# A change to a kernel

A Trainium2 kernel in raw Bass. Each change is traced through the code before it is run; then its result is given, and at the end why.

## The inputs

From the reference program:

~~~python
D_MODEL = 1024
BATCH = 1
SEQ = 1024
DEPTH = 1
DEC_BATCH = 1
DEC_SEQ = 512
PAST_LEN = 128
MLA_HEADS = 4
MLA_NOPE = 128
MLA_ROPE = 64
MLA_VDIM = 128
MLA_Q_LORA = 256
MLA_KV_LORA = 128
MLA_WIDTH = MLA_HEADS * MLA_VDIM
MLA_SCALE = (MLA_NOPE + MLA_ROPE) ** -0.5
ROPE_BASE = 10000.0
Q_BLOCK = 128
POOL_WINDOWS = (2, 4, 8, 16)
POOL_GROUPS = len(POOL_WINDOWS)
POOL_WIDTH = D_MODEL // 4
POOL_GROUP_DIM = POOL_WIDTH // POOL_GROUPS
GLA_HEADS = 4
GLA_WIDTH = D_MODEL // 4
GLA_KEY = GLA_WIDTH // 2
GLA_DK = GLA_KEY // GLA_HEADS
GLA_DV = GLA_WIDTH // GLA_HEADS
GLA_GATE_RANK = 16
GLA_GATE_NORM = 16.0
GLA_CHUNK = 64
MIX_WIDTH = MLA_WIDTH + POOL_WIDTH + GLA_WIDTH
NORM_EPS = 1e-6
IN_SIZES = (MLA_Q_LORA, MLA_KV_LORA, MLA_ROPE, MLA_WIDTH,
            POOL_WIDTH, POOL_WIDTH,
            GLA_KEY, GLA_KEY, GLA_WIDTH, GLA_GATE_RANK, GLA_GATE_RANK, GLA_WIDTH)
IN_COLS = sum(IN_SIZES)
IN_SPLITS = tuple(int(v) for v in np.cumsum(IN_SIZES)[:-1])
def setup_inputs(seed: int = 0) -> dict:
    key = jax.random.key(seed)
    ks = jax.random.split(key, 20)
    f32 = jnp.float32
    def nrm(k, shape, fan_in):
        return jax.random.normal(k, shape, f32) * (fan_in ** -0.5)
    def gain(k, shape):
        return 1.0 + 0.02 * jax.random.normal(k, shape, f32)
    return {
        "x_prompt": jax.random.normal(ks[0], (BATCH, SEQ, D_MODEL), f32),
        "x_sample": jax.random.normal(ks[1], (DEC_BATCH, DEC_SEQ, D_MODEL), f32),
        "norm_g": gain(ks[2], (DEPTH, D_MODEL)),
        "w_in": nrm(ks[3], (DEPTH, D_MODEL, IN_COLS), D_MODEL),
        "q_norm_g": gain(ks[4], (DEPTH, MLA_Q_LORA)),
        "w_uq": nrm(ks[5], (DEPTH, MLA_Q_LORA, MLA_HEADS * (MLA_NOPE + MLA_ROPE)), MLA_Q_LORA),
        "kv_norm_g": gain(ks[6], (DEPTH, MLA_KV_LORA)),
        "w_ukv": nrm(ks[7], (DEPTH, MLA_KV_LORA, MLA_HEADS * (MLA_NOPE + MLA_VDIM)), MLA_KV_LORA),
        "w_pool": nrm(ks[8], (DEPTH, POOL_GROUPS, POOL_GROUP_DIM, POOL_GROUP_DIM), POOL_GROUP_DIM),
        "pool_scale": gain(ks[9], (DEPTH, POOL_WIDTH)),
        "gk_up_fwd": nrm(ks[10], (DEPTH, GLA_GATE_RANK, GLA_KEY), GLA_GATE_RANK),
        "gk_bias_fwd": 0.1 * jax.random.normal(ks[11], (DEPTH, GLA_KEY), f32),
        "gk_up_bwd": nrm(ks[12], (DEPTH, GLA_GATE_RANK, GLA_KEY), GLA_GATE_RANK),
        "gk_bias_bwd": 0.1 * jax.random.normal(ks[13], (DEPTH, GLA_KEY), f32),
        "gla_norm_g": gain(ks[14], (DEPTH, GLA_DV)),
        "w_out": nrm(ks[15], (DEPTH, MIX_WIDTH, D_MODEL), MIX_WIDTH),
        "final_norm_g": gain(ks[16], (D_MODEL,)),
    }
def setup_inputs(seed=0):
    import zlib
    import numpy as np
    out = dict(_drawn_inputs(seed))
    spreads = {}
    factors = {'norm_g': 4.099,
     'q_norm_g': 34.569,
     'kv_norm_g': 31.957,
     'pool_scale': 85.51,
     'gk_up_fwd': 2.953,
     'gk_bias_fwd': 34.724,
     'gk_up_bwd': 2.968,
     'gk_bias_bwd': 35.704,
     'gla_norm_g': 200.0,
     'final_norm_g': 23.486}
    for name, (base, spread) in spreads.items():
        noise = np.random.default_rng([zlib.crc32(name.encode()), seed]).standard_normal(out[name].shape)
        drawn = base * np.exp(spread * noise) if base else spread * noise
        out[name] = __import__('jax').numpy.asarray(drawn.astype(out[name].dtype))
    for name, factor in factors.items():
        out[name] = (out[name] * factor).astype(out[name].dtype)
    return out
~~~

## The kernel

This version passes the check below. Parts that the changes do not touch are left out, as marked.

~~~python
from contextlib import ExitStack
import concourse.bass as bass
from concourse import mybir
F32 = mybir.dt.float32
F32R = mybir.dt.float32r
ALU = mybir.AluOpType
ACT = mybir.ActivationFunctionType
AX_X = mybir.AxisListType.X
P = 128
D_MODEL = 1024
SEQS = ((0, 1024), (1024, 512))
NT = 1536
TILES = NT // P
KT = D_MODEL // P
# ... lines 15 to 21 stand in the diff
Z_TILES = Z_PLAIN + Z_GATES
CHUNK = 64
CHUNKS = NT // CHUNK
FWD, BWD = 0, 1
HEADS = 4
GATE_RANK = 16
def rows_of(t):
    return bass.ds(t * P, P)
Z_AT = 0
AFTER_Z = Z_PLAIN * NT * 4
# ... lines 32 to 36 left out
class Region:
    def __init__(self, nc, at, end=SBUF_BYTES):
        self.nc, self.at, self.end = nc, at, end
        self.base = -(-nc.sbuf_base // 64) * 64
    def __call__(self, name, shape, dtype=F32):
        size = 4
        for n in shape[1:]:
            size *= n
        at, self.at = self.at, self.at + -(-size // 32) * 32
        assert self.at <= self.end, (name, self.at, self.end)
        return self.nc.alloc_sbuf_tensor_at(name, shape, dtype, offset=self.base + at)
def product(nc, out, a_hi, a_lo, b_hi, b_lo, first=True, last=True):
    nc.tensor.matmul(out, a_hi, b_hi, start=first, stop=False)
    nc.tensor.matmul(out, a_hi, b_lo, start=False, stop=False)
    return nc.tensor.matmul(out, a_lo, b_hi, start=False, stop=last)
X_SLOTS = 4
# ... lines 53 to 61 stand in the diff
BLOCKS = Z_TILES * TB
# ... lines 63 to 68 left out
DK, DV = 32, 64
ENDS = tuple(t0 // CHUNK for t0, _ in SEQS), tuple((t0 + n) // CHUNK - 1 for t0, n in SEQS)
# ... lines 71 to 74 left out
UNIT_CHUNKS = UNIT // CHUNK
# ... lines 76 to 82 stand in the diff
    with ExitStack() as mem:
        sem = cx.semaphore
        sb = Region(nc, AFTER_Z + 2 * H_BYTES, SUMS_AT)
        w_first = sb("z_w_raw", [P, D_MODEL])
        w_hi = sb("z_w_hi", [P, 2, D_MODEL], F32R)
# ... lines 88 to 94 stand in the diff
        pool_edge = sb("z_pool_edge", [P, 2, 2, POOL_PAD])
        pool_mean = sb("z_pool_mean", [P, 2])
# ... lines 97 to 99 left out
        decay = sb("g_decay", [P, 2, CHUNKS])
# ... lines 101 to 109 left out
        q_states = over_lr("g_q_states", [P, 2, HEADS, P])
# ... lines 111 to 116 left out
        g_row = norm("n_g_row", [P, D_MODEL])
# ... lines 118 to 138 stand in the diff
        half_set = sem("n_half_set")
# ... lines 140 to 147 left out
        gate_stored = [sem(f"z_gate_stored{s}") for s in range(2)]
# ... lines 149 to 151 left out
        z_emptied = sem("z_emptied")
        k_rope_stored = sem("z_k_rope_stored")
        early_loaded = sem("z_early_loaded")
        masks_loaded = sem("g_masks_loaded")
        keep_set = sem("z_keep_set")
# ... lines 157 to 162 stand in the diff
        pool_out = sem("g_pool_out")
# ... lines 164 to 166 left out
        v_taken = sem("g_v_taken")
        decay_ready = sem("g_decay_ready")
        k_expo = sem("g_k_expo")
        k_exp_done = sem("g_k_exp_done")
        k_scaled = sem("g_k_scaled")
# ... lines 172 to 179 stand in the diff
        ends_expo = sem("g_ends_expo")
# ... lines 181 to 200 left out
        EARLY_CONSTS, MASKS = 8, 1
# ... lines 202 to 223 left out
        def _(sp):
# ... lines 225 to 228 left out
            def load_w(o):
# ... lines 230 to 240 stand in the diff
            sp.dma_start(ident[:, :], dram["ident"]).then_inc(ident_loaded, 16)
# ... lines 242 to 250 left out
            sp.dma_start(pool_mean[:, :], dram["pool_mean"]).then_inc(early_loaded, 16)
            sp.dma_start(head_ones[:, :], dram["head_ones"]).then_inc(early_loaded, 16)
            sp.dma_start(gla_gain[:, :], dram["gla_gain"]).then_inc(early_loaded, 16)
            sp.dma_start(w_pool[:, :, :], dram["w_pool"]).then_inc(early_loaded, 16)
            sp.dma_start(pool_scale[:, :], dram["pool_scale"]).then_inc(early_loaded, 16)
            load_w(2)
            sp.wait_ge(z_emptied, 5)
# ... lines 258 to 271 stand in the diff
            for s in range(2):
                sp.wait_ge(gate_stored[s], 16 * Z_GATES * TB // 2)
        @block.scalar
        def _(act):
# ... lines 276 to 287 left out
            def split_hi(o):
# ... lines 289 to 291 left out
                nc.scalar.activation(w_hi[:, o % 2, :], raw_of(o)[:, :], ACT.Copy).then_inc(w_hi_ready, 1)
            def empty(i):
# ... lines 294 to 297 left out
                if FIRST_GATE_AT <= o < FIRST_GATE_AT + Z_GATES:
# ... lines 299 to 318 stand in the diff
                act.wait_ge(log_step, 6)
                nc.scalar.activation(decay[:, FWD, :], sums[FWD][:, :, CHUNK], ACT.Exp, scale=GATE_SCALE)\
                  .then_inc(decay_ready, 1)
                nc.scalar.activation(decay[:, BWD, :], sums[BWD][:, ::-1, CHUNK], ACT.Exp, scale=GATE_SCALE)\
                  .then_inc(decay_ready, 1)
            def decay_keys(n):
# ... lines 325 to 331 left out
                else:
                    source = sums[BWD][:, chunks, :CHUNK]
                nc.scalar.activation(k_decayed[:, n % 2, :].rearrange("p (c t) -> p c t", t=CHUNK), source,
# ... lines 335 to 343 stand in the diff
                nc.scalar.activation(values[:, :, 2 * n * P:2 * (n + 1) * P].rearrange("p a (n e) -> p a n e", n=2),
                                     psum[:, 4 + n % 2, :].rearrange("p (n a e) -> p a n e", n=2, a=2),
                                     ACT.Copy).then_inc(v_taken, 1)
            def take_pool(b):
                t = slice(b * BLK, (b + 1) * BLK)
                act.wait_ge(pool_mm, b + 1)
                for m in range(2):
                    nc.scalar.activation(z[:, Z_U + m, t], psum[:, 2 + m, :], ACT.Copy, scale=pool_scale[:, m:m + 1])\
# ... lines 352 to 375 stand in the diff
                    act.wait_ge(q_expo, GROUPS * u + g + 1)
                    nc.scalar.activation(q_level[s][:, group(g), :], q_level[s][:, group(g), :], ACT.Exp, scale=GATE_SCALE)\
                      .then_inc(q_exp_done, 1)
                    act.wait_ge(key_expo, GROUPS * u + g + 1)
                    nc.scalar.activation(k_level[s][:, group(g), :], k_level[s][:, group(g), :], ACT.Exp, scale=GATE_SCALE)\
                      .then_inc(key_exp_done, 1)
            def end_exponentials(u):
                s, chunks = u % 2, slice(u * UNIT_CHUNKS, (u + 1) * UNIT_CHUNKS)
                act.wait_ge(ends_expo, u + 1)
                nc.scalar.activation(q_ends[:, s, 0, :].rearrange("p (c t) -> p c t", t=CHUNK), sums[FWD][:, chunks, 1:],
                                     ACT.Exp, scale=GATE_SCALE).then_inc(ends_exp_done, 1)
                nc.scalar.activation(q_ends[:, s, 1, :], q_ends[:, s, 1, :], ACT.Exp, scale=GATE_SCALE)\
                  .then_inc(ends_exp_done, 1)
            def spread_states(t):
                act.wait_ge(ends_ready, t // 2 + 1)
                if t == 0:
                    act.wait_ge(states_cleared, 1)
                else:
                    act.wait_ge(o_mm, t)
                for head in range(HEADS):
                    rows = slice(DK * head, DK * (head + 1))
                    nc.scalar.activation(q_states[rows, :, head, :], q_ends[rows, (t // 2) % 2, :, (t % 2) * P:(t % 2 + 1) * P],
                                         ACT.Copy).then_inc(q_states_ready, 1)
# ... lines 399 to 436 left out
            def follow(p):
# ... lines 438 to 445 left out
                if at == 2:
# ... lines 447 to 452 left out
                    if t % 2 == 1 and t // 2 + 2 < UNITS:
                        exponentials(t // 2 + 2)
            for i in range(EARLY, BLOCKS):
# ... lines 456 to 506 stand in the diff
            def invert_root(n):
                pool.wait_ge(squares_done, n + 1)
                nc.gpsimd.tensor_tensor(rstd[:, n:n + 1], mean_sq[:, n:n + 1], eps[:, :], ALU.add).then_inc(eps_added, 1)
# ... lines 510 to 512 left out
            def split_lo(o):
                pool.wait_ge(w_hi_ready, o + 1)
                nc.gpsimd.tensor_tensor(w_lo[:, o % 2, :], raw_of(o)[:, :], w_hi[:, o % 2, :].bitcast(F32),
                                        ALU.subtract).then_inc(w_lo_ready, 1)
            def weight_decayed(n):
                pool.wait_ge(k_exp_done, n + 1)
                t = slice((n % TB) * BLK, (n % TB + 1) * BLK)
                nc.gpsimd.tensor_tensor(k_decayed[:, n % 2, :], k_decayed[:, n % 2, :], k[:, t], ALU.mult)\
                  .then_inc(k_scaled, 1)
            def key_exponents(u):
# ... lines 523 to 529 stand in the diff
                    for n in range(IN_GROUP * g, IN_GROUP * (g + 1)):
                        h = SPLITS[n]
                        nc.gpsimd.tensor_tensor(to(k_level[u % 2], n, h, 0), bound(sums[FWD], u, h),
                                                part(sums[FWD], u, h, 0, 1), ALU.subtract)
                        ins = nc.gpsimd.tensor_tensor(to(k_level[u % 2], n, h, 1), part(sums[BWD], u, h, 1, 0),
                                                      bound(sums[BWD], u, h), ALU.subtract)
                    ins.then_inc(key_expo, 1)
# ... lines 537 to 542 left out
            def invert_stats(b):
                pool.wait_ge(stats_taken, b + 1)
                nc.gpsimd.tensor_scalar(stats[:, :], stats[:, :], EPS, None, ALU.add).then_inc(stats_eps, 1)
                pool.wait_ge(stats_eps, b + 1)
                nc.gpsimd.tensor_tensor(stats[:, :], stats[:, :], minus_half[:, :].broadcast_to([P, 16]),
                                        ALU.pow).then_inc(stats_ready, 1)
# ... lines 549 to 551 left out
            for n in range(TILES):
                invert_root(n)
                if n in (4, 5):
                    split_lo(n - 4)
# ... lines 556 to 563 stand in the diff
            weight_decayed(2)
            weight_decayed(3)
            split_lo(7)
# ... lines 567 to 569 left out
            pool.wait_ge(k_mm, 2 * TB)
            pool.wait_ge(masks_loaded, 16)
            nc.gpsimd.memset(q_states[:, :, :, :], 0.0).then_inc(states_cleared, 1)
            weight_keys(0)
            split_lo(8)
# ... lines 575 to 588 stand in the diff
            def normalise(n):
                dve.wait_ge(rstd_ready, n + 1)
                nc.vector.scalar_tensor_tensor(out=x_norm[:, n % 2, :], in0=x_in[:, n % X_SLOTS, :],
                                               scalar=rstd[:, n:n + 1], in1=g_row[:, :],
                                               op0=ALU.mult, op1=ALU.mult).then_inc(norm_ready, 1)
            def take_lo(n):
                for half in range(2):
                    dve.wait_ge(hi_ready, 2 * n + half + 1)
                    at = (slice(None), slice(4 * half, 4 * half + 4), slice(n * P, (n + 1) * P))
# ... lines 598 to 604 left out
            def add_up_gates(d):
# ... lines 606 to 612 left out
                dve.wait_ge(log_step, 3 * d + 2)
                dve.wait_ge(keep_set, KEEP_STEPS)
                nc.vector.tensor_tensor_scan(flat, scan_keep[:, :], flat, 0.0, ALU.mult, ALU.add).then_inc(log_step, 1)
            def key_decays(n):
                chunks = slice(n * BLOCK_CHUNKS, (n + 1) * BLOCK_CHUNKS)
                if n >= 2:
                    dve.wait_ge(k_mm, n - 1)
# ... lines 620 to 661 stand in the diff
                if u >= 2:
                    dve.wait_ge(attn_mm, 2 * u - 2)
                for g in range(GROUPS):
                    for n in range(IN_GROUP * g, IN_GROUP * (g + 1)):
                        h = SPLITS[n]
                        nc.vector.tensor_tensor(to(q_level[u % 2], n, h, 1), part(sums[FWD], u, h, 1, 1),
                                                bound(sums[FWD], u, h), ALU.subtract)
                        ins = nc.vector.tensor_tensor(to(q_level[u % 2], n, h, 0), bound(sums[BWD], u, h),
# ... lines 670 to 677 stand in the diff
                        out=q_level[u % 2][:, group(g), :], in0=q_level[u % 2][:, group(g), :], scalar=0.5,
                        in1=q[:, unit_tokens(u)].unsqueeze(1).broadcast_to([P, IN_GROUP, UNIT]),
                        op0=ALU.mult, op1=ALU.mult).then_inc(q_ready, 1)
            def end_exponents(u):
# ... lines 682 to 686 left out
                nc.vector.tensor_tensor(q_ends[:, s, 1, :].rearrange("p (c t) -> p c t", t=CHUNK),
                                        sums[BWD][:, chunks, CHUNK:].broadcast_to([P, UNIT_CHUNKS, CHUNK]),
                                        sums[BWD][:, chunks, :CHUNK], ALU.subtract).then_inc(ends_expo, 1)
            def weight_ends(u):
                s = u % 2
                dve.wait_ge(ends_exp_done, 2 * u + 2)
                nc.vector.scalar_tensor_tensor(
                    out=q_ends[:, s, :, :], in0=q_ends[:, s, :, :], scalar=0.5,
# ... lines 695 to 703 stand in the diff
# ... lines 704 to 722 left out
# ... lines 723 to 743 stand in the diff
# ... lines 744 to 754 left out
        def _(pe):
# ... lines 756 to 778 left out
            def make_gates(n):
                d, tb = n // TB, n % TB
                rows = slice(4 * GATE_RANK, 6 * GATE_RANK)
                if n == 0:
                    pe.wait_ge(early_loaded, 16 * EARLY_CONSTS)
                    pe.wait_ge(z_emptied, 5)
# ... lines 785 to 787 left out
# ... lines 788 to 795 stand in the diff
                    t = (2 * n + a // 2) * P
                    mm = nc.tensor.transpose(psum[:, 4 + n % 2, a * P:(a + 1) * P], z[:, Z_V + a % 2, t:t + P], ident[:, :])
                mm.then_inc(v_mm, 1)
            def turn_keys(n):
                pe.wait_ge(k_scaled, n + 1)
                if n < 2:
                    pe.wait_ge(biased, 2 * TB)
                else:
                    pe.wait_ge(k_taken, n - 1)
                for a in range(4):
                    mm = nc.tensor.transpose(psum[:, 6 + n % 2, a * P:(a + 1) * P], k_decayed[:, n % 2, a * P:(a + 1) * P],
                                             ident[:, :])
                mm.then_inc(k_mm, 1)
            def pool_heads(b):
                if b == 0:
                    pe.wait_ge(pool_step, POOL_STEPS)
                    pe.wait_ge(z_emptied, EARLY)
                else:
                    pe.wait_ge(pool_out, 2 * b)
                for m in range(2):
                    mm = nc.tensor.matmul(psum[:, 2 + m, :], w_pool[:, m, :], z[:, Z_U + m, b * BLK:(b + 1) * BLK],
                                          start=True, stop=True)
                mm.then_inc(pool_mm, 1)
# ... lines 819 to 828 stand in the diff
                    for head in range(HEADS):
                        cols = slice(DK * head, DK * (head + 1))
                        for half in range(2):
# ... lines 832 to 845 stand in the diff
# ... lines 846 to 850 left out
                for n in range(LEVELS):
                    for head in range(HEADS):
                        rows = slice(DK * head, DK * (head + 1))
# ... lines 854 to 863 left out
            def output(t):
                b = t // 4
# ... lines 866 to 872 stand in the diff
                for half in range(2):
                    c = 2 * t + half
                    first = True
                    for d in range(2):
                        if c in ENDS[d]:
                            continue
                        at = c - 1 if d == FWD else CHUNKS - 2 - c
# ... lines 880 to 886 stand in the diff
                    cols = slice((head // 2) * 256 + (t % 4) * CHUNK, (head // 2) * 256 + (t % 4 + 1) * CHUNK)
                    for half in range(2):
                        rows = slice(CHUNK * half, CHUNK * (half + 1))
# ... lines 890 to 910 left out
            def mixing(i, half):
                if half == 0:
# ... lines 913 to 915 left out
# ... lines 916 to 964 stand in the diff
# ... lines 965 to 984 left out
HALF_ROPE = ROPE // 2
MLA_SCALE = (NOPE + ROPE) ** -0.5
def phase_mla_prepare(nc, cx, dram, rope_dram, k_rope_dram, z, psum, ident, keep):
    with ExitStack() as mem:
        sem = cx.semaphore
        sb = Region(nc, keep.next_at)
# ... lines 991 to 1003 left out
        squares = [Region(nc, keep.w_q_at)("p_squares0", [P, NT])] + \
# ... lines 1005 to 1020 left out
        pool_step = sem("p_pool_step")
# ... lines 1022 to 1188 left out
        def _(pe):
# ... lines 1190 to 1228 left out
                                         ident[:, :])
# ... lines 1230 to 1236 stand in the diff
        self.cq_lo = high("mla_cq_lo", [P, 2, NT], F32R)
        self.w_q_at = high.at
# ... lines 1239 to 1247 left out
        self.q_scale = high("mla_q_scale", [P, TILES])
# ... lines 1249 to 1255 stand in the diff
        self.share_row = latents("a_share_row", [P, 2, PAIR])
        self.gate_first = latents("o_gate_first", [P, KT, P])
SEQ_TILES = tuple((t0 // P, n // P) for t0, n in SEQS)
QUERY_TILES = [(f + n, f, count) for f, count in SEQ_TILES for n in range(count)]
STEPS = HEADS * TILES
# ... lines 1261 to 1266 left out
    count, tile_end, query_end = 0, {}, {}
# ... lines 1268 to 1279 left out
    count = QUERY_TILES[m % TILES][2] // 4
# ... lines 1281 to 1289 left out
        sem = cx.semaphore
        sb = Region(nc, keep.next_at)
# ... lines 1292 to 1300 left out
        total = sb("a_total", [P, STEPS])
# ... lines 1302 to 1462 left out
            def output(p):
                h = p // (2 * TB)
                pe.wait_ge(share_ready, 2 * p + 2)
                pe.wait_ge(latent_lo_ready, p + 1)
                for n in range(2):
                    nc.tensor.transpose(psum[:, 6 + p % 2, PAIR + n * P:PAIR + (n + 1) * P],
                                        share[:, 2 * p + n:2 * p + n + 1].broadcast_to([P, P]), ident[:, :])
                product(nc, psum[:, 6 + p % 2, :PAIR], keep.w_v_hi[:, h * P:(h + 1) * P], keep.w_v_lo[:, h * P:(h + 1) * P],
                        latent_hi[:, p % 2, :], latent_lo[:, p % 2, :]).then_inc(output_done, 1)
# ... lines 1472 to 1486 left out
        sem = cx.semaphore
        mla_mixed, w_raw = keep.mixed, keep.w_out
        sb = Region(nc, MLA_AT + MLA_BYTES + KT * D_MODEL * 4)
# ... lines 1490 to 1494 left out
        low = Region(nc, Z_AT, Z_V * NT * 4)
# ... lines 1496 to 1498 left out
        squares = low_z("o_squares", [P, 2, D_MODEL])
# ... lines 1500 to 1695 left out
def hymba_encoder_kernel(nc, dram, y_dram):
    with ExitStack() as whole:
        cx = Semaphores(nc, whole)
        scratch = lambda name, shape, dt: nc.dram_tensor(name, shape, dt, kind="Internal").ap()
        psum = whole.enter_context(nc.psum_tensor("psum", [P, 8, BLK], F32))
        ident = Region(nc, SBUF_BYTES, SBUF_BYTES + P * 4)("ident", [P, P])
        gates_dram = scratch("gates_scratch", (Z_GATES, P, NT), F32)
# ... lines 1703 to 1731 left out
        u, rows = g // 2, slice(64 * (g % 2), 64 * (g % 2) + 64)
# ... lines 1733 to 1757 left out
    for tile, start, end, at in IN_COLUMNS:
# ... lines 1759 to 1763 left out
        at = 64 * (g % 2)
# ... lines 1765 to 1802 left out
~~~

## The check

Each version is built for the chip and then run in the instruction-level simulator with its race detector on. The run must end, and the outputs must be finite and agree with the reference within bounds. A version can fail by a data race, a semaphore race, a deadlock, NaN or inf, wrong values, a read of memory that it has not written, or a refusal by the build. The simulator fills memory that was never written with NaN and refuses most reads of bytes that still belong to an earlier tile. The race detector takes semaphore waits and drains, with what follows from them, as order. Queue order serves between TensorE's matmuls and transposes, except in the row-tile case below; on another engine it does not order a compute instruction's write after an earlier compute instruction's read, whatever the distance. It also counts as data races, when nothing orders them, two engines on one PSUM bank and 32-partition quadrant, reads included; two matmuls from different row tiles of one tiling mode into one bank and quadrant; and two Pool instructions in which different Q7 cores both read or both write the same 16 partitions, the cores being counted from each operand's start partition. A wait on an engine's compute instruction covers its earlier compute instructions. Most reads of SBUF or PSUM bytes last written under another tensor's name are refused, padding included.

## Change 1, to the kernel above

~~~diff
--- before.py
+++ after.py
@@ -15,7 +15,7 @@
 BLK = 512
 TB = NT // BLK
 EPS = 1e-6
-Z_LR, Z_Q, Z_K, Z_V, Z_U, Z_CQ, Z_CKV = 0, 1, 2, 3, 5, 7, 9
+Z_LR, Z_K, Z_Q, Z_V, Z_U, Z_CQ, Z_CKV = 0, 1, 2, 3, 5, 7, 9
 Z_PLAIN = 10
 Z_GATES = 8
 Z_FIRST_GATE = Z_CQ
@@ -53,9 +53,9 @@
 EARLY_BLOCKS = ((0, 0), (1, 0), (0, 1), (1, 1), (0, 2), (1, 2))
 POOL_PAD = 8
 PADDED = NT + 2 * len(SEQS) * POOL_PAD
-POOL_STEPS = 30
+POOL_STEPS = 22
 POOL_AT = (POOL_PAD, SEQS[0][1] + 3 * POOL_PAD)
-ORDER = (Z_LR, Z_K, Z_U, Z_U + 1, Z_V, Z_V + 1, Z_Q) + tuple(range(Z_FIRST_GATE, Z_FIRST_GATE + Z_GATES)) + \
+ORDER = (Z_LR, Z_U, Z_U + 1, Z_K, Z_V, Z_V + 1, Z_Q) + tuple(range(Z_FIRST_GATE, Z_FIRST_GATE + Z_GATES)) + \
     (Z_CKV + Z_GATES, Z_CQ + Z_GATES, Z_CQ + Z_GATES + 1)
 FIRST_GATE_AT = 7
 GATE_PLACE = (0, 1, 2, 3, 6, 7, 4, 5)
@@ -76,7 +76,8 @@
 GROUPS = 2
 IN_GROUP = len(SPLITS) // GROUPS
 BLOCK_CHUNKS = BLK // CHUNK
-FIRST_LEVEL_BLOCK = 24
+FIRST_LEVEL_BLOCK = 21
+POOL_STEPS_FIRST = 10
 def gla_point(i, half):
     return 2 * (i - FIRST_LEVEL_BLOCK) + half
 def phase_front(nc, cx, dram, gates_dram, pool_dram, k_rope_dram, h_hi, h_lo, z, psum, ident, sums):
@@ -88,7 +89,7 @@
         w_lo = sb("z_w_lo", [P, 2, D_MODEL], F32R)
         stage = sb("z_gate", [P, 2, BLK])
         state_at = sb.at
-        state = sb("g_state", [P, 2, DV, CHUNKS])
+        state = sb("g_state", [P, 2, CHUNKS, DV])
         gate_up = sb("z_gate_up", [P, 2, P])
         w_pool = sb("g_w_pool", [P, 2, P])
         gate_bias = sb("z_gate_bias", [P, 2])
@@ -118,21 +119,19 @@
         soften_mem = Region(nc, Z_CQ * NT * 4, AFTER_Z)
         log_gate = soften_mem("z_log_gate", [P, 2, NT])
         soft = soften_mem("z_soft", [P, NT])
-        pool_mem = Region(nc, Z_CQ * NT * 4, AFTER_Z)
+        pool_mem = Region(nc, Z_Q * NT * 4, (Z_V + 2) * NT * 4)
         window_sums = [pool_mem(f"z_window_sums{n}", [P, PADDED]) for n in range(2)]
-        k_turned = Region(nc, AFTER_Z - 2 * BLK * 4, AFTER_Z)("g_k_turned", [P, 2, 4, P])
+        k_turned = Region(nc, AFTER_Z - 6 * BLK * 4, AFTER_Z)("g_k_turned", [P, 2 * TB, 4, P])
         main = Region(nc, work_at, AFTER_Z)
         q_level, k_level = [], []
         for slot in range(2):
             q_level.append(main(f"g_q_level{slot}", [P, len(SPLITS), UNIT]))
-            spread_at = main.at
             k_level.append(main(f"g_k_level{slot}", [P, len(SPLITS), UNIT]))
         q_ends = main("g_q_ends", [P, 2, 2, UNIT])
         attn = main("g_attn", [P, 2, HEADS, CHUNK])
-        decay_spread = Region(nc, spread_at, AFTER_Z)("g_decay_spread", [P, DV * CHUNKS])
         q, k = z[:, Z_Q, :], z[:, Z_K, :]
         values = z[:, Z_V:Z_V + 2, :]
-        squares = z[:, Z_Q:Z_Q + 2, :]
+        squares = z[:, Z_K:Z_K + 2, :]
         x_loaded = [sem(f"n_x_loaded{s}") for s in range(X_SLOTS)]
         g_loaded = sem("n_g_loaded")
         ident_loaded = sem("n_ident_loaded")
@@ -157,6 +156,7 @@
         gate_mm = sem("z_gate_mm")
         biased = sem("z_biased")
         soft_step = sem("z_soft_step")
+        pool_padded = sem("z_pool_padded")
         log_step = sem("z_log_step")
         pool_step = sem("z_pool_step")
         pool_mm = sem("g_pool_mm")
@@ -172,8 +172,7 @@
         k_mm = sem("g_k_mm")
         k_taken = sem("g_k_taken")
         kv_mm = sem("g_kv_mm")
-        kv_taken = sem("g_kv_taken")
-        state_ready = sem("g_state_ready")
+        state_step = sem("g_state_step")
         q_expo = sem("g_q_expo")
         q_exp_done = sem("g_q_exp_done")
         q_ready = sem("g_q_ready")
@@ -230,11 +229,6 @@
                 if o >= 2:
                     sp.wait_ge(w_lo_ready, 1 if o == 2 else o)
                 sp.dma_start(raw_of(o)[:, :], dram["w_z"][ORDER[o], :, :]).then_inc(w_loaded[int(o == 1)], 16)
-            def store_gate(i):
-                g = i // TB - FIRST_GATE_AT
-                t = (i % TB) * BLK
-                sp.wait_ge(z_emptied, i + 1)
-                sp.dma_start(gates_dram[GATE_PLACE[g], :, t:t + BLK], stage[:, i % 2, :]).then_inc(gate_stored[i % 2], 16)
             load_x(0)
             sp.dma_start(g_row[:, :], dram["norm_g"].partition_broadcast(P)).then_inc(g_loaded, 16)
             load_x(1)
@@ -258,14 +252,11 @@
             sp.dma_start(k_rope_dram[:, :], z[0:4 * GATE_RANK, Z_LR, :]).then_inc(k_rope_stored, 16)
             for o in range(3, Z_TILES):
                 load_w(o)
-                if o == 5:
+                if o == 6:
                     sp.wait_ge(biased, 2 * TB)
                     sp.wait_ge(k_rope_stored, 16)
                     sp.dma_start(level_mask[:, :, :], dram["level_mask"].rearrange("p (l i) -> p l i", l=LEVELS))\
                       .then_inc(masks_loaded, 16)
-                if FIRST_GATE_AT <= o - 2 < FIRST_GATE_AT + Z_GATES:
-                    for tb in range(TB):
-                        store_gate(TB * (o - 2) + tb)
             sp.wait_ge(attn_mm, TILES)
             sp.dma_start(z[:, Z_U:Z_U + 2, :], pool_dram.rearrange("a p t -> p a t")).then_inc(pool_back, 16)
             sp.wait_ge(pool_back, 16)
@@ -299,20 +290,31 @@
                     if i >= TB * FIRST_GATE_AT + 2:
                         act.wait_ge(gate_stored[i % 2], 16 * ((i - TB * FIRST_GATE_AT) // 2))
                     nc.scalar.activation(stage[:, i % 2, :], bank, ACT.Copy).then_inc(z_emptied, 1)
+                    if i > TB * FIRST_GATE_AT:
+                        store_gate(i - 1)
                 elif tile == Z_Q:
                     nc.scalar.activation(z[:, Z_Q, t], bank, ACT.Copy, scale=2.0 * GLA_Q_SCALE).then_inc(z_emptied, 1)
                 else:
+                    if tile == Z_V and tb == 0:
+                        act.wait_ge(pool_step, POOL_STEPS)
                     if i == TB * (FIRST_GATE_AT + Z_GATES):
+                        store_gate(i - 1)
                         act.wait_ge(o_mm, TILES)
                     place = tile if tile < Z_FIRST_GATE else tile - Z_GATES
                     nc.scalar.activation(z[:, place, t], bank, ACT.Copy).then_inc(z_emptied, 1)
+            def store_gate(i):
+                t = (i % TB) * BLK
+                act.wait_ge(z_emptied, i + 1)
+                act.dma_start(gates_dram[GATE_PLACE[i // TB - FIRST_GATE_AT], :, t:t + BLK], stage[:, i % 2, :])\
+                  .then_inc(gate_stored[i % 2], 16)
             def soften(d):
                 act.wait_ge(biased, TB * (d + 1))
                 if d:
-                    act.wait_ge(log_step, 3)
+                    act.wait_ge(log_step, 2)
                 nc.scalar.activation(soft[:, :], log_gate[:, d, :], ACT.Abs).then_inc(soft_step, 1)
                 act.wait_ge(soft_step, 3 * d + 1)
                 nc.scalar.activation(soft[:, :], soft[:, :], ACT.Exp, scale=-1.0).then_inc(soft_step, 1)
+            def finish_softening(d):
                 act.wait_ge(soft_step, 3 * d + 2)
                 nc.scalar.activation(soft[:, :], soft[:, :], ACT.Ln, bias=1.0).then_inc(soft_step, 1)
             def decays():
@@ -335,9 +337,7 @@
                                      ACT.Exp, scale=GATE_SCALE).then_inc(k_exp_done, 1)
             def take_keys(n):
                 act.wait_ge(k_mm, n + 1)
-                if n >= 2:
-                    act.wait_ge(kv_mm, n - 1)
-                nc.scalar.activation(k_turned[:, n % 2, :, :], psum[:, 6 + n % 2, :].rearrange("p (a e) -> p a e", a=4),
+                nc.scalar.activation(k_turned[:, n, :, :], psum[:, 6 + n % 2, :].rearrange("p (a e) -> p a e", a=4),
                                      ACT.Copy).then_inc(k_taken, 1)
             def take_values(n):
                 act.wait_ge(v_mm, n + 1)
@@ -352,24 +352,6 @@
                       .then_inc(pool_out, 1)
                 act.wait_ge(pool_out, 2 * b + 2)
                 act.dma_start(pool_dram[:, :, t].rearrange("a p t -> p a t"), z[:, Z_U:Z_U + 2, t]).then_inc(pool_stored, 16)
-            def take_states(d):
-                act.wait_ge(kv_mm, TB * (d + 1))
-                sign = 1 if d == FWD else -1
-                for far in range(2):
-                    tiles = 8 if far == 0 else 4
-                    for half in range(2):
-                        c = 16 * far + half
-                        places = state[:, d, :, :] if d == FWD else state[:, d, :, ::-1]
-                        nc.scalar.activation(places[:, :, c:c + 2 * tiles - 1:2].rearrange("p e c -> p c e"),
-                                             psum[:, 2 + 2 * far + half, 0:tiles * DV].rearrange("p (c e) -> p c e", e=DV),
-                                             ACT.Copy).then_inc(kv_taken, 1)
-                if d:
-                    act.wait_ge(state_ready, 1)
-                else:
-                    act.wait_ge(decay_ready, 6)
-                nc.scalar.activation(decay_spread[:, :].rearrange("p (e c) -> p e c", c=CHUNKS),
-                                     decay[:, d, :].unsqueeze(1).broadcast_to([P, DV, CHUNKS]), ACT.Copy)\
-                  .then_inc(kv_taken, 1)
             def exponentials(u):
                 s = u % 2
                 for g in range(GROUPS):
@@ -456,51 +438,48 @@
                 for half in range(2):
                     if gla_point(i, half) >= 0:
                         follow(gla_point(i, half))
+                if i == 17:
+                    take_values(0)
+                    take_values(1)
+                    take_keys(2)
+                    take_keys(3)
+                    decay_keys(4)
+                    decay_keys(5)
+                if i == 18:
+                    take_values(2)
+                    take_values(3)
+                    take_keys(4)
+                    take_keys(5)
+                if i == 19:
+                    take_values(4)
+                    take_values(5)
+                    exponentials(0)
+                if i == 20:
+                    end_exponentials(0)
+                    spread_states(0)
+                    exponentials(1)
                 empty(i)
                 if i % TB == TB - 1 and i // TB + 2 < Z_TILES:
                     split_hi(i // TB + 2)
                 if i == 7:
                     soften(FWD)
                 if i == 8:
+                    finish_softening(FWD)
+                if i == 9:
                     soften(BWD)
                 if i == 10:
+                    finish_softening(BWD)
+                if i in (13, 14, 15):
+                    take_pool(i - 13)
+                if i == 13:
                     decays()
-                if i == 11:
                     decay_keys(0)
                     decay_keys(1)
-                if i == 16:
+                if i == 15:
                     take_keys(0)
                     take_keys(1)
                     decay_keys(2)
                     decay_keys(3)
-                if i == 15:
-                    take_pool(0)
-                if i == 16:
-                    take_pool(1)
-                if i == 17:
-                    take_pool(2)
-                    take_values(0)
-                    take_values(1)
-                if i == 18:
-                    for n in range(2, 6):
-                        take_values(n)
-                if i == 19:
-                    take_keys(2)
-                    decay_keys(4)
-                if i == 20:
-                    take_keys(3)
-                    decay_keys(5)
-                    exponentials(0)
-                if i == 21:
-                    take_states(FWD)
-                    take_keys(4)
-                if i == 22:
-                    take_keys(5)
-                if i == 23:
-                    take_states(BWD)
-                    end_exponentials(0)
-                    spread_states(0)
-                    exponentials(1)
             act.wait_ge(pool_stored, 16 * TB)
         @block.gpsimd
         def _(pool):
@@ -523,7 +502,7 @@
                 if u == 0:
                     pool.wait_ge(pool_stored, 16 * TB)
                 if u == 1:
-                    pool.wait_ge(state_ready, 2)
+                    pool.wait_ge(kv_mm, 2 * TB)
                 if u >= 2:
                     pool.wait_ge(attn_mm, 2 * u - 2)
                 for g in range(GROUPS):
@@ -556,8 +535,24 @@
             nc.gpsimd.memset(scan_keep[:, :], 1.0).then_inc(keep_set, 1)
             pool.wait_ge(keep_set, 1)
             nc.gpsimd.memset(scan_keep[:, :].rearrange("p (c t) -> p c t", t=CHUNK + 1)[:, :, 0:1], 0.0).then_inc(keep_set, 1)
-            for o in range(2, 6):
-                split_lo(o)
+            def lay_out_pool(u):
+                even, odd = window_sums
+                if u:
+                    pool.wait_ge(pool_step, POOL_STEPS_FIRST)
+                nc.gpsimd.memset(odd[:, 0:1], 0.0)
+                nc.gpsimd.memset(even[:, 0:POOL_PAD], 0.0)
+                nc.gpsimd.memset(even[:, POOL_AT[1] - 2 * POOL_PAD:POOL_AT[1]], 0.0)
+                nc.gpsimd.memset(even[:, PADDED - POOL_PAD:], 0.0)
+                pool.wait_ge(z_emptied, TB * (u + 2))
+                for (t0, n), at in zip(SEQS, POOL_AT):
+                    ins = nc.gpsimd.tensor_copy(even[:, at:at + n], z[:, Z_U + u, t0:t0 + n])
+                ins.then_inc(pool_padded, 1)
+            split_lo(2)
+            split_lo(3)
+            lay_out_pool(0)
+            split_lo(4)
+            lay_out_pool(1)
+            split_lo(5)
             weight_decayed(0)
             weight_decayed(1)
             split_lo(6)
@@ -575,14 +570,14 @@
             key_exponents(1)
             weight_keys(1)
             for u in range(2, UNITS):
-                split_lo(u + 7)
                 key_exponents(u)
                 if u == 4:
                     invert_stats(0)
                 weight_keys(u)
+                split_lo(u + 7)
             for o in range(UNITS + 7, Z_TILES):
-                if o in (14, 16):
-                    invert_stats(o // 2 - 6)
+                if o in (13, 15):
+                    invert_stats((o - 11) // 2)
                 split_lo(o)
         @block.vector
         def _(dve):
@@ -620,42 +615,30 @@
                 nc.vector.tensor_tensor(k_decayed[:, n % 2, :].rearrange("p (c t) -> p c t", t=CHUNK),
                                         sums[FWD][:, chunks, CHUNK:].broadcast_to([P, BLOCK_CHUNKS, CHUNK]),
                                         sums[FWD][:, chunks, 1:], ALU.subtract).then_inc(k_expo, 1)
-            def end_decays():
-                dve.wait_ge(decay_ready, 2)
-                firsts = ENDS[FWD], tuple(CHUNKS - 1 - c for c in ENDS[BWD])
-                for d in range(2):
-                    for c in firsts[d]:
-                        nc.vector.memset(decay[:, d, c:c + 1], 0.0).then_inc(decay_ready, 1)
             steps = [0]
             def step(instruction):
                 steps[0] += 1
                 instruction.then_inc(pool_step, 1)
                 dve.wait_ge(pool_step, steps[0])
-            def pool_windows():
+            def pool_windows(u):
                 even, odd = window_sums
-                dve.wait_ge(early_loaded, 16 * EARLY_CONSTS)
-                dve.wait_ge(z_emptied, 4 * TB)
-                for u in range(2):
-                    step(nc.vector.memset(even[:, :], 0.0))
-                    step(nc.vector.memset(odd[:, :], 0.0))
+                upper = slice(64, P)
+                dve.wait_ge(pool_padded, u + 1)
+                step(nc.vector.tensor_tensor(odd[:, 1:], even[:, :-1], even[:, 1:], ALU.add))
+                rows = upper if u == 0 else slice(0, P)
+                step(nc.vector.tensor_tensor(even[rows, 1:-1], odd[rows, :-2], odd[rows, 2:], ALU.add))
+                if u == 1:
+                    step(nc.vector.tensor_tensor(odd[:, 2:-2], even[:, :-4], even[:, 4:], ALU.add))
+                    step(nc.vector.tensor_tensor(even[upper, 4:-4], odd[upper, :-8], odd[upper, 8:], ALU.add))
+                for rows, total in ((slice(0, 64), odd), (upper, even)):
                     for (t0, n), at in zip(SEQS, POOL_AT):
-                        step(nc.vector.tensor_copy(even[:, at:at + n], z[:, Z_U + u, t0:t0 + n]))
-                    upper = slice(64, P)
-                    step(nc.vector.tensor_tensor(odd[:, 1:], even[:, :-1], even[:, 1:], ALU.add))
-                    rows = upper if u == 0 else slice(0, P)
-                    step(nc.vector.tensor_tensor(even[rows, 1:-1], odd[rows, :-2], odd[rows, 2:], ALU.add))
-                    if u == 1:
-                        step(nc.vector.tensor_tensor(odd[:, 2:-2], even[:, :-4], even[:, 4:], ALU.add))
-                        step(nc.vector.tensor_tensor(even[upper, 4:-4], odd[upper, :-8], odd[upper, 8:], ALU.add))
-                    for rows, total in ((slice(0, 64), odd), (upper, even)):
-                        for (t0, n), at in zip(SEQS, POOL_AT):
-                            ends = total[rows, at:at + n].rearrange("p (a b) -> p a b", b=POOL_PAD)[:, ::n // POOL_PAD - 1, :]
-                            step(nc.vector.tensor_tensor(ends, ends, pool_edge[rows, u, :, :], ALU.mult))
-                            out = z[rows, Z_U + u, t0:t0 + n]
-                            step(nc.vector.scalar_tensor_tensor(out=out, in0=total[rows, at:at + n],
-                                                                scalar=pool_mean[rows, u:u + 1], in1=out,
-                                                                op0=ALU.mult, op1=ALU.subtract))
-                assert steps[0] == POOL_STEPS
+                        ends = total[rows, at:at + n].rearrange("p (a b) -> p a b", b=POOL_PAD)[:, ::n // POOL_PAD - 1, :]
+                        step(nc.vector.tensor_tensor(ends, ends, pool_edge[rows, u, :, :], ALU.mult))
+                        out = z[rows, Z_U + u, t0:t0 + n]
+                        step(nc.vector.scalar_tensor_tensor(out=out, in0=total[rows, at:at + n],
+                                                            scalar=pool_mean[rows, u:u + 1], in1=out,
+                                                            op0=ALU.mult, op1=ALU.subtract))
+                assert steps[0] == (POOL_STEPS if u else POOL_STEPS_FIRST)
             def query_exponents(u):
                 if u == 0:
                     dve.wait_ge(pool_stored, 16 * TB)
@@ -670,8 +653,8 @@
                                                       part(sums[BWD], u, h, 0, 0), ALU.subtract)
                     ins.then_inc(q_expo, 1)
             def weight_queries(u):
-                if u == 0:
-                    dve.wait_ge(z_emptied, 7 * TB)
+                if u % 2 == 0:
+                    dve.wait_ge(z_emptied, 6 * TB + u // 2 + 1)
                 for g in range(GROUPS):
                     dve.wait_ge(q_exp_done, GROUPS * u + g + 1)
                     nc.vector.scalar_tensor_tensor(
@@ -695,9 +678,30 @@
                     in1=q[:, unit_tokens(u)].unsqueeze(1).broadcast_to([P, 2, UNIT]),
                     op0=ALU.mult, op1=ALU.mult).then_inc(ends_ready, 1)
             def scan_states(d):
-                dve.wait_ge(kv_taken, 5 * d + 5)
-                flat = state[:, d, :, :].rearrange("p e c -> p (e c)")
-                nc.vector.tensor_tensor_scan(flat, decay_spread[:, :], flat, 0.0, ALU.mult, ALU.add).then_inc(state_ready, 1)
+                dve.wait_ge(kv_mm, TB * (d + 1))
+                if d == FWD:
+                    dve.wait_ge(decay_ready, 2)
+                counts = [n // CHUNK for _, n in (SEQS if d == FWD else SEQS[::-1])]
+                done = CHUNKS * d
+                last = [0, 0]
+                for n in range(max(counts)):
+                    for run, count in enumerate(counts):
+                        if n >= count:
+                            continue
+                        at = counts[0] * run + n
+                        c = at if d == FWD else CHUNKS - 1 - at
+                        col = (c // 2 % 8) * DV
+                        added = psum[:, 2 + 2 * (c // 16) + c % 2, col:col + DV]
+                        if n == 0:
+                            ins = nc.vector.tensor_copy(state[:, d, at, :], added)
+                        else:
+                            dve.wait_ge(state_step, last[run])
+                            ins = nc.vector.scalar_tensor_tensor(out=state[:, d, at, :], in0=state[:, d, at - 1, :],
+                                                                 scalar=decay[:, d, at:at + 1], in1=added,
+                                                                 op0=ALU.mult, op1=ALU.add)
+                        ins.then_inc(state_step, 1)
+                        done += 1
+                        last[run] = done
             def choose(t):
                 if t == 0:
                     dve.wait_ge(masks_loaded, 16 * MASKS)
@@ -723,21 +727,21 @@
             dve.wait_ge(early_loaded, 16 * EARLY_CONSTS)
             for n in range(2 * TB):
                 add_bias(n)
-            for d in range(2):
-                add_up_gates(d)
+            pool_windows(0)
+            add_up_gates(FWD)
+            pool_windows(1)
+            add_up_gates(BWD)
             dve.wait_ge(k_rope_stored, 16)
             key_decays(0)
             key_decays(1)
-            pool_windows()
             key_decays(2)
-            end_decays()
             query_exponents(0)
             query_exponents(1)
             weight_queries(0)
             scan_states(FWD)
             end_exponents(0)
+            weight_ends(0)
             scan_states(BWD)
-            weight_ends(0)
             for t in range(TILES):
                 u = t // 2
                 choose(t)
@@ -788,8 +792,8 @@
                 nc.tensor.matmul(psum[:, 6 + n % 2, :], gate_up[rows, d, :], z[rows, Z_LR, tb * BLK:(tb + 1) * BLK],
                                  start=True, stop=True).then_inc(gate_mm, 1)
             def turn_values(n):
-                if n == 0:
-                    pe.wait_ge(z_emptied, 6 * TB)
+                if n % 2 == 0:
+                    pe.wait_ge(z_emptied, 5 * TB + n // 2 + 1)
                 if n >= 2:
                     pe.wait_ge(v_taken, n - 1)
                 for a in range(4):
@@ -819,10 +823,11 @@
             def add_up(n):
                 d, tb = n // TB, n % TB
                 if n == 0:
-                    pe.wait_ge(v_taken, TILES // 2)
                     pe.wait_ge(pool_out, 2 * TB)
+                if n < TB:
+                    pe.wait_ge(v_taken, 2 * n + 2 if n < TB - 1 else TILES // 2)
                 if n == TB:
-                    pe.wait_ge(kv_taken, 4)
+                    pe.wait_ge(state_step, CHUNKS)
                 pe.wait_ge(k_taken, n + 1)
                 for a in range(4):
                     t = 4 * tb + a
@@ -832,14 +837,14 @@
                             rows = slice(CHUNK * half, CHUNK * (half + 1))
                             at = (t % 8) * DV
                             mm = nc.tensor.matmul(psum[cols, 2 + 2 * (t // 8) + half, at:at + DV],
-                                                  k_turned[rows, n % 2, a, cols],
+                                                  k_turned[rows, n, a, cols],
                                                   values[rows, head // 2, t * P + (head % 2) * DV:t * P + (head % 2 + 1) * DV],
                                                   start=True, stop=True, skip_group_check=True)
                 mm.then_inc(kv_mm, 1)
             def compare(t):
                 u, s = t // 2, (t // 2) % 2
                 if t == 0:
-                    pe.wait_ge(kv_taken, 9)
+                    pe.wait_ge(state_step, 2 * CHUNKS)
                 else:
                     pe.wait_ge(attn_step, STEPS_IN_MASK * t)
                 if t % 4 == 2 and t > 4:
@@ -866,7 +871,7 @@
                 pe.wait_ge(attn_step, STEPS_IN_MASK * (t + 1))
                 pe.wait_ge(q_states_ready, HEADS * (t + 1))
                 if t == 0:
-                    pe.wait_ge(state_ready, 2)
+                    pe.wait_ge(state_step, 2 * CHUNKS)
                     pe.wait_ge(k_taken, 2 * TB)
                 elif t % 4 == 0:
                     pe.wait_ge(o_taken, 2 * b)
@@ -880,7 +885,7 @@
                         for head in range(HEADS):
                             cols = slice((head // 2) * 256 + (t % 4) * CHUNK, (head // 2) * 256 + (t % 4 + 1) * CHUNK)
                             nc.tensor.matmul(psum[64 * (head % 2):64 * (head % 2) + 64, 6 + half, cols],
-                                             state[:, d, :, at], q_states[:, d, head, half * CHUNK:(half + 1) * CHUNK],
+                                             state[:, d, at, :], q_states[:, d, head, half * CHUNK:(half + 1) * CHUNK],
                                              start=first and head < 2, stop=False, skip_group_check=True)
                         first = False
                 for head in range(HEADS):
@@ -916,49 +921,37 @@
                     if i == 7:
                         make_gates(4)
                         make_gates(5)
-                    if i == 16:
+                    if i in (13, 14, 15):
+                        pool_heads(i - 13)
+                    if i == 15:
                         turn_keys(0)
                         turn_keys(1)
-                        pool_heads(0)
                     if i == 17:
-                        pool_heads(1)
+                        turn_keys(2)
+                        turn_keys(3)
                     if i == 18:
-                        pool_heads(2)
+                        turn_keys(4)
+                        turn_keys(5)
                     if i == 19:
-                        turn_values(2)
-                        turn_values(3)
+                        add_up(2)
                     if i == 20:
-                        add_up(0)
-                        turn_keys(2)
-                    if i == 21:
-                        add_up(1)
-                        turn_keys(3)
-                    if i == 22:
-                        turn_keys(4)
-                    if i == 23:
-                        add_up(4)
+                        for n in range(TB, 2 * TB):
+                            add_up(n)
                 else:
                     if i == 6:
                         make_gates(2)
                         make_gates(3)
+                    if 16 <= i < 19:
+                        turn_values(2 * (i - 16))
+                        turn_values(2 * (i - 16) + 1)
                     if i == 18:
-                        turn_values(0)
-                        turn_values(1)
-                    if i == 19:
-                        turn_values(4)
-                        turn_values(5)
-                    if i == 21:
-                        add_up(2)
-                    if i == 22:
-                        add_up(3)
-                        turn_keys(5)
-                    if i == 23:
-                        add_up(5)
+                        add_up(0)
+                        add_up(1)
                 p = gla_point(i, half)
                 if p >= 0 and p % 3 == 0 and p // 3 < TILES:
                     compare(p // 3)
-                if p >= 4 and (p - 4) % 3 == 0 and (p - 4) // 3 < TILES:
-                    output((p - 4) // 3)
+                if p >= 3 and p % 3 == 0 and p // 3 <= TILES:
+                    output(p // 3 - 1)
                 if p >= 17 and (p - 17) % 12 == 0 and (p - 17) // 12 < TB:
                     sum_squares((p - 17) // 12)
                 if p >= 20 and (p - 20) % 12 == 0 and (p - 20) // 12 < TB:
@@ -1230,7 +1223,7 @@
             mm.then_inc(tokens_mm, 1)
 class MlaKeep:
     def __init__(self, nc):
-        low = Region(nc, Z_Q * NT * 4, Z_Q * NT * 4 + 2 * NT * 4)
+        low = Region(nc, Z_K * NT * 4, Z_K * NT * 4 + 2 * NT * 4)
         high = Region(nc, MLA_AT)
         self.mixed = high("mla_mixed", [P, HEADS, NT])
         self.cq_hi = high("mla_cq_hi", [P, 2, NT], F32R)
@@ -1249,7 +1242,7 @@
         self.next_at = high.at
         self.k_rope = low("mla_k_rope", [P, NT], F32R)
         self.k_rope_lo = low("mla_k_rope_lo", [P, NT], F32R)
-        self.low_free = Region(nc, Z_AT, Z_Q * NT * 4)
+        self.low_free = Region(nc, Z_AT, Z_K * NT * 4)
         self.w_out = Region(nc, MLA_AT + MLA_BYTES)("o_w_raw", [P, KT, D_MODEL])
         latents = Region(nc, Z_CQ * NT * 4, AFTER_Z)
         self.weights = latents("a_weights", [P, SLOTS, 1024])
~~~

### Trace

1. The diff, in order.
- Z_K and Z_Q swap (K tile 1, Q tile 2). ORDER becomes LR, U, U+1, K, V, V+1, Q, gates. POOL_STEPS goes to 22 and FIRST_LEVEL_BLOCK to 21.
- `state` becomes [P,2,CHUNKS,DV]; the window sums move to Z_Q..Z_V+1; `k_turned` grows to 6 slots; `decay_spread` goes; `squares` is named by Z_K.
- Semaphores: `pool_padded` and `state_step` are new; `kv_taken` and `state_ready` go.
- Gate stores move from SP to ACT; the softening splits; `take_states` goes; ACT hooks are re-timed.
- Pool gains `lay_out_pool`, and its splits are reordered. DVE loses `end_decays`, splits the pool windows and scans states chunk by chunk.
- PE hooks are re-timed, `output` moves to p%3==0, and `MlaKeep` is renamed by Z_K.

2. Tile swap. `squares` was tiles 1,2 and still is. `MlaKeep` low started at tile 1 and still does. The early blocks now empty LR and U. Where `norm` places its tiles is left out, so an overlap with Z_U cannot be tested.

3. Window sums. Base 2*6144 = 12288; each is 1568*4 = 6272. `even` is 12288..18560 and `odd` 18560..24832, below the limit 30720. They cover Q, V and 256 bytes of V+1. Can V be emptied on top? ACT waits `pool_step, POOL_STEPS` before V block 0 (i=12); V+1 and Q come later.

4. Is `even` fully written? 0:8 memset, 8:1032 copied, 1032:1048 memset, 1048:1560 copied, 1560:1568 memset. `odd[:,0]` is set and `odd[:,1:]` computed. For u=1 Pool waits `pool_step` 10, so DVE's reads are over. Counts: u=0 is 1+1+8 = 10, u=1 is 4+8 = 12, total 22. The asserts hold.

5. Does `lay_out_pool` see data? u=0 waits z_emptied 6, all early blocks, U included. u=1 waits 9, the end of U+1. `split_lo(4)` in between needs `split_hi(4)`, issued after block 8; no cycle.

6. Softening. ACT at i=9 waits `log_step` 2, which needs `pool_windows(0)` and the first two FWD log steps, with soft_step 3 from i=8. The scan waits `3*d+2`, so step 2 is the one before it. Whether step 2 is the last reader of `soft` is left out; the scan itself names only `scan_keep` and `flat`.

7. Pool heads at 13..15 wait pool_step 22, reached before V block 0 is emptied, and z_emptied EARLY for banks 2,3. Later ones wait pool_out 2b. `take_pool(b)` follows pool_mm b+1. This closes.

8. Values. Pair n covers 256 tokens. `turn_values(0)` waits z_emptied 16, V+1 block 0; n=2 waits 17, n=4 waits 18. The bank of n≥2 is freed by v_taken n-1. PE at i=18 half 1 reaches n=5, waiting v_taken 4. ACT gives 3 and 4 at its i=18 hook, needing v_mm 4 from PE i=17, then k_mm 6 from PE i=18 half 0. `turn_keys(5)` needs k_taken 4, given at ACT i=17, and k_scaled 6 behind `decay_keys(5)` there. No cycle.

9. `add_up(0)` and `add_up(1)` write banks 2,3 after pool_out 6 and v_taken 2 and 4. `add_up(2)` writes 4,5 after v_taken 6. BWD waits state_step 24, when FWD's PSUM reads have finished.

10. `scan_states`. FWD counts (16,8): at=0 and 16 are copies, then at=1 waits last[0]=1 and at=17 waits last[1]=2. For c=17, t=8, so bank 2+2+1=5, column 0, as `add_up` writes it. BWD counts (8,16): at=0 is c=23 and at=8 is c=15. Decay BWD was written with `::-1`, so index `at` matches. The ends are copies, so zeroed decays are not needed. Only `added` is in PSUM. Each read of state[at-1] has a semaphore wait; the Trainium skill calls such same-engine waits often required. The last value is 48, which `compare(0)` and `output(0)` await.

11. `k_turned` starts at 61440-12288 = 49152. With a work area that starts at Z_U (30720; the `pool_stored` waits suggest it) and six splits of a 64-chunk, `q_level0`, `k_level0`, `q_level1`, `k_level1` take 6144 each: `k_level1` is 49152..55296, `q_ends` 55296..59392, `attn` 59392..61440, an exact fit. Slots 0..2 lie under `k_level1`; `key_exponents(1)` waits kv_mm 6, closed. Slot 5 lies under `attn`; its first writer, ACT's `copy_top(0)`, waits attn_mm 1 from `compare(0)`, which waits state_step 48, given by `scan_states(BWD)` behind its wait for kv_mm 6.

12. Slot 3 (55296..57344) lies under `q_ends` s=0. `end_exponents(0)` stands after scan FWD (kv_mm 3) and before scan BWD, while `add_up(3)` reads slot 3 from state_step 24 on. What orders them? If nothing does, this is a race. The waits at the head of `end_exponents` are in left-out lines. ACT's writes there come behind `ends_expo`, so a kv_mm wait in that head would cover both. This stays open; the old slot 0 also lay under `q_ends` (s=1), so such a wait has a reason to be there, but it is unseen.

13. ACT at i=20: `end_exponentials(0)`, then `spread_states(0)` needs ends_ready 1. `weight_ends(0)` is now before scan BWD, fine. `exponentials(1)` needs `key_exponents(1)`, hence kv_mm 6, hence PE i=20 half 0, which needs state_step 24. DVE gets there after q_exp_done from ACT i=19. With a kv_mm 6 wait in `end_exponents`, PE still needs only step 24. No cycle.

14. `weight_queries` waits 19, 20, 21 for u=0, 2, 4: Q blocks 0, 1, 2. Right.

15. Gate stores. `store_gate(21)` is issued in empty(22); empty(23) waits gate_stored[1] 16. The last, 44, is issued at i=45. One DMA per semaphore is in flight, and ACT waits z_emptied before issuing.

16. Pool tail: stats 0 at u=4 (sum at p=17, i=29), split 11 needed at i=33. Stats 1 before split 13 (p=29 is i=35, needed at 39), stats 2 before split 15 (p=41 is i=41, needed at 45). `output(t)` at p=3t+3 follows `compare(t+1)`; the last is p=36. No block waits for itself.

17. Weighing. Counts, indices, bank handovers and wait chains agree. The riskiest access is `q_ends` s=0 over `k_turned` slot 3, whose guard would lie in the unprinted head of `end_exponents`. If it is missing, a data race is met first. The `k_level1` twin is closed by `pool.wait_ge(kv_mm, 2 * TB)`, so this overlap was attended to. No fault is proved by the printed lines; the forecast is a pass, with that race as the main alternative.

Verdict before the run: it passes the check (chance of passing: 60 in 100).

### Result

The version deadlocked.

~~~text
DeadlockException: Deadlock detected!
simulate(): machine quiescent with 57 timeline(s) still parked — deadlock:
  core 0 I-1272: parked on SemWait { wait: SyncWait { sync_type: semaphore, id: 158, ant_name: Some("g_top_copied"), wait_mode: sem_ge_imm, wait_value: Some(1), wait_reg: None }, receive_overhead_ns: 7 }
  core 0 I-148: parked on SemWait { wait: SyncWait { sync_type: semaphore, id: 119, ant_name: Some("z_w_lo_ready"), wait_mode: sem_ge_imm, wait_value: Some(9), wait_reg: None }, receive_overhead_ns: 0 }
  core 0 I-2576: parked on SemWait { wait: SyncWait { sync_type: semaphore, id: 121, ant_name: Some("z_emptied"), wait_mode: sem_ge_imm, wait_value: Some(21), wait_reg: None }, receive_overhead_ns: 29 }
[cut]
~~~

## Trying a fix

The cut message shows waits for `z_w_lo_ready` 9 and `z_emptied` 21: `split_lo(8)` and `empty(20)` never finished. ACT now runs `exponentials(1)` at i=20 ahead of `empty(20)`. It waits `key_expo` up to 4, which `key_exponents(1)` gives. Pool puts that behind `split_lo(8)`, which waits `w_hi_ready` 9. `split_hi(8)` gives the ninth count, and 20//3+2 = 8 places it after `empty(20)`. The circle is closed. Moving `exponentials(1)` from after block 23 to before block 20 set it off. `g_top_copied` is likely downstream. Pool has to reach `key_exponents(1)` without `split_lo(8)`. The change already put `split_lo(u+7)` after `weight_keys(u)` in the loop; u=1, written out above it, was missed. Moving the split there keeps the new ACT timing. The loop's other units have no such circle.

~~~diff
--- before.py
+++ after.py
@@ -567,7 +567,7 @@
             nc.gpsimd.memset(q_states[:, :, :, :], 0.0).then_inc(states_cleared, 1)
             weight_keys(0)
-            split_lo(8)
             key_exponents(1)
             weight_keys(1)
+            split_lo(8)
             for u in range(2, UNITS):
                 key_exponents(u)
~~~

`key_exponents(1)` then needs only `kv_mm` 6 from PE at i=20, so ACT finishes `exponentials(1)`, empties block 20 and issues `split_hi(8)`. `split_lo(8)` follows before PE needs it at i=24, and no count changes. `split_lo(9)` and later ones need `split_hi` calls that stand before the next unit's exponentials. The unseen guard of `q_ends` over `k_turned` slot 3, and the left-out body of `follow`, remain the main risks. A pass is somewhat likelier than not. Chance of passing: 64 in 100.

The patched version passed the check.

The run confirms that moving one Pool line ends the deadlock and that no race or wrong value lay behind it; the patched version was not run on a chip. The patch cures the fault and keeps the early `exponentials(1)`. It gives up starting `split_lo(8)` ahead of `key_exponents(1)` and `weight_keys(1)`. Placing `exponentials(1)` after `split_hi(8)` would also break the circle. That the loop's other units are free of it cannot be read from the printed lines alone, since part of `follow` is left out; the passing run bears it out.

## Why change 1 failed

The rule comes from the code: an engine's stream stops at an unmet wait, so everything issued behind it is held too. Before the change `exponentials(1)` stood at i=23, after `split_hi(8)`, so Pool could pass `split_lo(8)` and reach `key_exponents(1)`. A chip would hang too, as the Trainium skill on debugging hangs lists unsatisfiable semaphore waits as a cause.

The trace in hindsight. Step 13 went wrong. It examined this very call, "`exponentials(1)` needs `key_exponents(1)`, hence kv_mm 6", followed only the wait inside the function, and ended "No cycle". It assumed that Pool could reach the call, and never visited the Pool line just before it.

Step 16 checked the later weight splits only against the statistics and closed with "No block waits for itself". That is false for block 20: its emptying stands behind the stuck call. Step 17's "wait chains agree" falls with it, and so does its "No fault is proved by the printed lines", since every line of this cycle is printed. Step 5 had made the needed kind of check for `split_lo(4)`, but it was not repeated for 8.

The race held open in step 12, `q_ends` over `k_turned` slot 3, lies in lines that the repair leaves alone, and the patched version met no race there.

To carry over. When a hook moves to an earlier block, compare it with everything that its own engine now issues behind it and used to issue ahead of it, and list every wait that the producing engine must pass before the awaited increment, not only the waits inside the producing function.
